# Rescheduling of the expert dot products across the routing windows and half steps, with earlier route hand-off and finer waits at the start of each value group

A Trainium2 kernel in raw Bass, reviewed for correctness before it was run.

## The reference

~~~python
import math
import jax, jax.numpy as jnp
from jax import lax
import numpy as np
D_MODEL = 1024
BATCH = 1
SEQ = 512
DEPTH = 2
DEC_BATCH = 8
DEC_SEQ = 1
PAST_LEN = 2048
PAGE_SIZE = 128
N_MIXERS = 2
N_GMLP = (DEPTH + 1) // 2
N_ATT = DEPTH // 2
CHUNK = 128
GMLP_WIDTH = 2 * D_MODEL
GMLP_GROUPS = 8
GMLP_GROUP_DIM = GMLP_WIDTH // GMLP_GROUPS
N_HEADS = 16
HEAD_DIM = D_MODEL // N_HEADS
N_KV_HEADS = 4
GROUP = N_HEADS // N_KV_HEADS
IDX_HEADS = 8
IDX_DIM = 64
TOPK_MAX = 256
Q_BLOCK = 128
ROPE_THETA = 10000.0
IDX_SCALE = (IDX_DIM ** -0.5) * (IDX_HEADS ** -0.5)
ATT_SIZES = (N_HEADS * HEAD_DIM, N_KV_HEADS * HEAD_DIM, N_KV_HEADS * HEAD_DIM,
             IDX_HEADS * IDX_DIM, IDX_DIM, IDX_HEADS)
ATT_PROJ = sum(ATT_SIZES)
PEER_HEADS = 8
N_KEYS = 128
N_EXPERTS = N_KEYS * N_KEYS
PEER_TOPK = 16
PEER_KEY_DIM = 256
PEER_HALF = PEER_KEY_DIM // 2
PEER_BLOCK = 128
EPS = 1e-6
kernel_name = "gmlp_dsa_peer_hybrid_step"
def _rms(x, g):
    xf = x.astype(jnp.float32)
    y = xf * lax.rsqrt(jnp.mean(xf * xf, axis=-1, keepdims=True) + EPS)
    return (y * g.astype(jnp.float32)).astype(x.dtype)
def _rope(x, pos):
    half = x.shape[-1] // 2
    inv = jnp.exp(-math.log(ROPE_THETA) * jnp.arange(half, dtype=jnp.float32) / half)
    ang = pos.astype(jnp.float32)[:, None] * inv[None, :]
    cos = jnp.cos(ang)[:, None, :]
    sin = jnp.sin(ang)[:, None, :]
    xf = x.astype(jnp.float32)
    x1, x2 = xf[..., :half], xf[..., half:]
    return jnp.concatenate([x1 * cos - x2 * sin, x2 * cos + x1 * sin], axis=-1).astype(x.dtype)
def _gmlp_mix(h, w_in, v_g, w_s, b_s, w_out):
    B, T, _ = h.shape
    uv = h @ w_in
    u, v = uv[..., :GMLP_WIDTH], uv[..., GMLP_WIDTH:]
    v = _rms(v, v_g)
    n_chunks = -(-T // CHUNK)
    pad = n_chunks * CHUNK - T
    vp = jnp.pad(v, ((0, 0), (0, pad), (0, 0))).reshape(B, n_chunks, CHUNK, GMLP_GROUPS, GMLP_GROUP_DIM)
    causal = jnp.tril(jnp.ones((CHUNK, CHUNK), dtype=bool))
    ws = jnp.where(causal, w_s, 0)
    mixed = jnp.einsum('gts,bcsgd->bctgd', ws, vp) + b_s.T[None, None, :, :, None]
    mixed = mixed.reshape(B, n_chunks * CHUNK, GMLP_WIDTH)[:, :T]
    return (u * mixed) @ w_out, v
def _att_project(h, w_in, qn_g, kn_g, ikn_g, pos):
    B, T, _ = h.shape
    p = h @ w_in
    splits = [int(s) for s in np.cumsum(ATT_SIZES)[:-1]]
    q, k, v, qi, ki, wi = jnp.split(p, splits, axis=-1)
    q = _rope(_rms(q.reshape(B, T, N_HEADS, HEAD_DIM), qn_g), pos)
    k = _rope(_rms(k.reshape(B, T, N_KV_HEADS, HEAD_DIM), kn_g), pos)
    v = v.reshape(B, T, N_KV_HEADS, HEAD_DIM)
    qi = _rope(qi.reshape(B, T, IDX_HEADS, IDX_DIM), pos)
    ki = _rope(_rms(ki, ikn_g)[:, :, None, :], pos)[:, :, 0]
    return q, k, v, qi, ki, wi
def _sparse_attend(q, qi, wi, ki_all, q_pos, n_keep, gather_kv):
    B, Tq = q.shape[0], q.shape[1]
    s = jax.nn.relu(jnp.einsum('bthd,bsd->bths', qi, ki_all))
    score = jnp.einsum('bths,bth->bts', s, wi).astype(jnp.float32) * IDX_SCALE
    key_pos = jnp.arange(ki_all.shape[1])
    admissible = key_pos[None, :] <= q_pos[:, None]
    score = jnp.where(admissible[None], score, -jnp.inf)
    _, idx = lax.top_k(score, n_keep)
    sel_ok = idx <= q_pos[None, :, None]
    k_sel, v_sel = gather_kv(idx)
    qg = q.reshape(B, Tq, N_KV_HEADS, GROUP, HEAD_DIM)
    logits = jnp.einsum('bthgd,btnhd->bthgn', qg, k_sel).astype(jnp.float32) * (HEAD_DIM ** -0.5)
    logits = jnp.where(sel_ok[:, :, None, None, :], logits, -jnp.inf)
    prob = jax.nn.softmax(logits, axis=-1).astype(v_sel.dtype)
    o = jnp.einsum('bthgn,btnhd->bthgd', prob, v_sel)
    return o.reshape(B, Tq, N_HEADS * HEAD_DIM)
def _take_rows(a, idx):
    return jax.vmap(lambda ab, ib: ab[ib])(a, idx)
def _att_prompt(h, w_in, qn_g, kn_g, ikn_g, w_out):
    B, S, _ = h.shape
    pos = jnp.arange(S)
    q, k, v, qi, ki, wi = _att_project(h, w_in, qn_g, kn_g, ikn_g, pos)
    n_keep = min(TOPK_MAX, S // 4)
    nb = S // Q_BLOCK
    def gather(idx):
        return _take_rows(k, idx), _take_rows(v, idx)
    def blocks(a):
        return a.reshape((B, nb, Q_BLOCK) + a.shape[2:]).swapaxes(0, 1)
    def one_block(args):
        qb, qib, wib, posb = args
        return _sparse_attend(qb, qib, wib, ki, posb, n_keep, gather)
    o = lax.map(one_block, (blocks(q), blocks(qi), blocks(wi), pos.reshape(nb, Q_BLOCK)))
    o = o.swapaxes(0, 1).reshape(B, S, N_HEADS * HEAD_DIM)
    return o @ w_out, k, v, ki
def _att_sample(h, ck, cv, cik, page_table, w_in, qn_g, kn_g, ikn_g, w_out):
    B, T, _ = h.shape
    pos = PAST_LEN + jnp.arange(T)
    q, k, v, qi, ki, wi = _att_project(h, w_in, qn_g, kn_g, ikn_g, pos)
    n_pages = PAST_LEN // PAGE_SIZE
    ki_past = cik[page_table].reshape(B, n_pages * PAGE_SIZE, IDX_DIM)
    ki_all = jnp.concatenate([ki_past, ki], axis=1)
    n_keep = min(TOPK_MAX, (PAST_LEN + T) // 4)
    def gather(idx):
        is_new = (idx >= PAST_LEN)[..., None, None]
        past = jnp.minimum(idx, PAST_LEN - 1)
        phys = jnp.take_along_axis(page_table, (past // PAGE_SIZE).reshape(B, -1), axis=1).reshape(idx.shape)
        off = past % PAGE_SIZE
        new = jnp.clip(idx - PAST_LEN, 0, T - 1)
        k_sel = jnp.where(is_new, _take_rows(k, new), ck[phys, off])
        v_sel = jnp.where(is_new, _take_rows(v, new), cv[phys, off])
        return k_sel, v_sel
    o = _sparse_attend(q, qi, wi, ki_all, pos, n_keep, gather)
    return o @ w_out, k, v, ki
def _peer(h, w_q, sub_k1, sub_k2, expert_u, expert_v):
    shape = h.shape
    x = h.reshape(-1, D_MODEL)
    n = x.shape[0]
    nb = -(-n // PEER_BLOCK)
    xp = jnp.pad(x, ((0, nb * PEER_BLOCK - n), (0, 0))).reshape(nb, PEER_BLOCK, D_MODEL)
    def one_block(xb):
        q = (xb @ w_q).reshape(PEER_BLOCK, PEER_HEADS, 2, PEER_HALF)
        s1 = jnp.einsum('thd,kd->thk', q[:, :, 0], sub_k1).astype(jnp.float32)
        s2 = jnp.einsum('thd,kd->thk', q[:, :, 1], sub_k2).astype(jnp.float32)
        v1, i1 = lax.top_k(s1, PEER_TOPK)
        v2, i2 = lax.top_k(s2, PEER_TOPK)
        cand = (v1[..., :, None] + v2[..., None, :]).reshape(PEER_BLOCK, PEER_HEADS, PEER_TOPK * PEER_TOPK)
        cand_idx = (i1[..., :, None] * N_KEYS + i2[..., None, :]).reshape(PEER_BLOCK, PEER_HEADS, PEER_TOPK * PEER_TOPK)
        top_s, top_pos = lax.top_k(cand, PEER_TOPK)
        eidx = jnp.take_along_axis(cand_idx, top_pos, axis=-1)
        gate = jax.nn.softmax(top_s, axis=-1)
        u = expert_u[eidx]
        act = jax.nn.gelu(jnp.einsum('thkd,td->thk', u, xb))
        vv = expert_v[eidx]
        return jnp.einsum('thk,thkd->td', (gate * act).astype(vv.dtype), vv)
    y = lax.map(one_block, xp).reshape(-1, D_MODEL)[:n]
    return y.reshape(shape)
def setup_inputs(seed: int = 0) -> dict:
    key = jax.random.key(seed)
    ks = jax.random.split(key, 24)
    n_pages = PAST_LEN // PAGE_SIZE
    n_used = DEC_BATCH * n_pages
    n_pool = (5 * n_used + 3) // 4
    f32 = jnp.float32
    def nrm(k, shape, scale):
        return jax.random.normal(k, shape, f32) * scale
    def gain(k, shape):
        return 1.0 + 0.02 * jax.random.normal(k, shape, f32)
    page_table = jax.random.permutation(ks[0], n_pool)[:n_used].reshape(DEC_BATCH, n_pages).astype(jnp.int32)
    return {
        "x_prompt": nrm(ks[1], (BATCH, SEQ, D_MODEL), 1.0),
        "x_sample": nrm(ks[2], (DEC_BATCH, DEC_SEQ, D_MODEL), 1.0),
        "cache_k": nrm(ks[3], (N_ATT, n_pool, PAGE_SIZE, N_KV_HEADS, HEAD_DIM), 1.0),
        "cache_v": nrm(ks[4], (N_ATT, n_pool, PAGE_SIZE, N_KV_HEADS, HEAD_DIM), 1.0),
        "cache_idx_k": nrm(ks[5], (N_ATT, n_pool, PAGE_SIZE, IDX_DIM), 1.0),
        "page_table": page_table,
        "norm_mix_g": gain(ks[6], (DEPTH, D_MODEL)),
        "norm_ffn_g": gain(ks[7], (DEPTH, D_MODEL)),
        "gmlp_w_in": nrm(ks[8], (N_GMLP, D_MODEL, 2 * GMLP_WIDTH), D_MODEL ** -0.5),
        "gmlp_v_g": gain(ks[9], (N_GMLP, GMLP_WIDTH)),
        "gmlp_w_s": nrm(ks[10], (N_GMLP, GMLP_GROUPS, CHUNK, CHUNK), CHUNK ** -0.5),
        "gmlp_b_s": gain(ks[11], (N_GMLP, GMLP_GROUPS, CHUNK)),
        "gmlp_w_out": nrm(ks[12], (N_GMLP, GMLP_WIDTH, D_MODEL), 0.5 * GMLP_WIDTH ** -0.5),
        "att_w_in": nrm(ks[13], (N_ATT, D_MODEL, ATT_PROJ), D_MODEL ** -0.5),
        "att_q_norm_g": gain(ks[14], (N_ATT, HEAD_DIM)),
        "att_k_norm_g": gain(ks[15], (N_ATT, HEAD_DIM)),
        "att_idx_k_norm_g": gain(ks[16], (N_ATT, IDX_DIM)),
        "att_w_out": nrm(ks[17], (N_ATT, N_HEADS * HEAD_DIM, D_MODEL), (N_HEADS * HEAD_DIM) ** -0.5),
        "peer_w_q": nrm(ks[18], (DEPTH, D_MODEL, PEER_HEADS * PEER_KEY_DIM), D_MODEL ** -0.5),
        "peer_sub_k1": nrm(ks[19], (DEPTH, N_KEYS, PEER_HALF), PEER_HALF ** -0.5),
        "peer_sub_k2": nrm(ks[20], (DEPTH, N_KEYS, PEER_HALF), PEER_HALF ** -0.5),
        "peer_u": nrm(ks[21], (DEPTH, N_EXPERTS, D_MODEL), D_MODEL ** -0.5),
        "peer_v": nrm(ks[22], (DEPTH, N_EXPERTS, D_MODEL), 0.1),
    }
def reference(x_prompt, x_sample, cache_k, cache_v, cache_idx_k, page_table,
              norm_mix_g, norm_ffn_g,
              gmlp_w_in, gmlp_v_g, gmlp_w_s, gmlp_b_s, gmlp_w_out,
              att_w_in, att_q_norm_g, att_k_norm_g, att_idx_k_norm_g, att_w_out,
              peer_w_q, peer_sub_k1, peer_sub_k2, peer_u, peer_v):
    xp, xs = x_prompt, x_sample
    kp_l, vp_l, ip_l, ks_l, vs_l, is_l, cv_l = [], [], [], [], [], [], []
    for layer in range(DEPTH):
        a = layer // N_MIXERS
        hp = _rms(xp, norm_mix_g[layer])
        hs = _rms(xs, norm_mix_g[layer])
        if layer % N_MIXERS == 0:
            op, _ = _gmlp_mix(hp, gmlp_w_in[a], gmlp_v_g[a], gmlp_w_s[a], gmlp_b_s[a], gmlp_w_out[a])
            os_, v_rows = _gmlp_mix(hs, gmlp_w_in[a], gmlp_v_g[a], gmlp_w_s[a], gmlp_b_s[a], gmlp_w_out[a])
            cv_l.append(v_rows)
        else:
            op, kp, vp, ip = _att_prompt(hp, att_w_in[a], att_q_norm_g[a], att_k_norm_g[a],
                                         att_idx_k_norm_g[a], att_w_out[a])
            os_, ksm, vsm, ism = _att_sample(hs, cache_k[a], cache_v[a], cache_idx_k[a], page_table,
                                             att_w_in[a], att_q_norm_g[a], att_k_norm_g[a],
                                             att_idx_k_norm_g[a], att_w_out[a])
            kp_l.append(kp); vp_l.append(vp); ip_l.append(ip)
            ks_l.append(ksm); vs_l.append(vsm); is_l.append(ism)
        xp = xp + op
        xs = xs + os_
        xp = xp + _peer(_rms(xp, norm_ffn_g[layer]), peer_w_q[layer], peer_sub_k1[layer],
                        peer_sub_k2[layer], peer_u[layer], peer_v[layer])
        xs = xs + _peer(_rms(xs, norm_ffn_g[layer]), peer_w_q[layer], peer_sub_k1[layer],
                        peer_sub_k2[layer], peer_u[layer], peer_v[layer])
    new_k_prompt = jnp.stack(kp_l)
    new_v_prompt = jnp.stack(vp_l)
    new_idx_k_prompt = jnp.stack(ip_l)
    new_k_sample = jnp.stack(ks_l)
    new_v_sample = jnp.stack(vs_l)
    new_idx_k_sample = jnp.stack(is_l)
    new_chunk_v_sample = jnp.stack(cv_l)
    return (xp, xs, new_k_prompt, new_v_prompt, new_idx_k_prompt,
            new_k_sample, new_v_sample, new_idx_k_sample, new_chunk_v_sample)
_drawn_inputs = setup_inputs
def setup_inputs(seed=0):
    import zlib
    import numpy as np
    out = dict(_drawn_inputs(seed))
    spreads = {}
    factors = {'norm_ffn_g': 4.304,
     'gmlp_v_g': 2.776,
     'gmlp_b_s': 3.549,
     'att_q_norm_g': 8.0,
     'att_k_norm_g': 2.892}
    for name, (base, spread) in spreads.items():
        noise = np.random.default_rng([zlib.crc32(name.encode()), seed]).standard_normal(out[name].shape)
        drawn = base * np.exp(spread * noise) if base else spread * noise
        out[name] = __import__('jax').numpy.asarray(drawn.astype(out[name].dtype))
    for name, factor in factors.items():
        out[name] = (out[name] * factor).astype(out[name].dtype)
    return out
~~~

## The kernel before

This version passed the check below.

Parts that the change does not touch are left out, as marked.

~~~python
import math
from contextlib import ExitStack
import numpy as np
import concourse.bass as bass
from concourse import mybir
F32 = mybir.dt.float32
F32R = mybir.dt.float32r
BF16 = mybir.dt.bfloat16
U32 = mybir.dt.uint32
I32 = mybir.dt.int32
ALU = mybir.AluOpType
ACT = mybir.ActivationFunctionType
AX = mybir.AxisListType.X
P = 128
D = 1024
KC = D // P
TP, TS = 512, 8
T = TP + TS
HT = T // 2
NB = 5
BLOCK = [(b * P, P) for b in range(4)] + [(TP, TS)]
EPS = 1e-6
WIDTH = 2 * D
VT = WIDTH // P
GROUPS = 8
NHEAD, NKV, HD, IH = 16, 4, 64, 8
PH, NK, TOPK = 8, 128, 16
HTN = 2 * PH
SLOTS = PH * TOPK
TG = 16
ND = 400
D0 = TP - ND
NSG = D0 // TG
NGR = NSG + 1
NDOT = NGR * TOPK
EDGE = 4
PAIRS = EDGE * TOPK + (TOPK - EDGE) * EDGE
NG = ND // TG
NDB = TP // P
SR = PH * TS
RB = 4
GRP = 8
LOW = -3.0e38
PHASES = [("v_in", VT), ("u_in", VT), ("w_out", VT), ("q0", HTN), ("s0", NK), ("y0", NK),
          ("att", 20), ("ao", 8), ("q1", HTN), ("s1", NK), ("y1", NK)]
BASE = {}
N_SLABS = 0
# ... lines 48 to 50 left out
LEN = dict(PHASES)
DVE_TILES = {}
# ... lines 53 to 56 left out
MIX_AFTER = [[]] * 6 + [[0], [1], [2, 3], [4, 5], [6, 7], [8, 9], [10, 11], [12, 13], [14], [15]]
ACT_TILES = {"s0": 0, "s1": NK}
# ... lines 59 to 64 left out
OUTS = {"yT": (P, KC, T), "chunk_v": (TS, WIDTH), "kT": (HD, NKV, T), "vT": (P, 2, T), "kiT": (HD, T)}
TILES = [("ki", 0)] + [("qi", j) for j in range(4)] + [("k", j) for j in range(NKV // 2)] + [
    ("q", j) for j in range(8)] + [("v", j) for j in range(2)]
NT = 17
ATT_SLABS = 20
NORMED = {"ki": 2, "k": 1, "q": 0}
ROPED = {"ki", "k", "q", "qi"}
PAST, PAGES, NPOOL = 2048, 16, 160
SK = PAST + 1
UNIT = 4
NU = PAGES // UNIT
UK = UNIT * P
IDX_SCALE = (HD ** -0.5) * (IH ** -0.5)
KEEP_P, KEEP_S = 128, 256
LANES = P // TS
ITEMS = 4 * NHEAD
DIGITS = 32 // 4 + 3
STEPS = NU * TS
OUT = -1.0e30
SP_SAMPLES = 5
DIGIT_AFTER = [min(3 * k + 5, STEPS - 1) for k in range(DIGITS)]
ROUNDS_FIRST = KEEP_P // 8 - DIGITS
VSLOTS, VPAGES = 3, 2
VSTEPS = PAGES // VPAGES
VSTAGES = 2 * VSTEPS
def build(nc, a, outs, layers=2):
    LAST_L = layers - 1
    stop_slab = N_SLABS if layers == 2 else BASE["att"]
    es = ExitStack()
    with es:
        def sem(name):
            return es.enter_context(nc.semaphore(name))
        START = 16512
# ... lines 98 to 192 left out
        HG = TG // 2
# ... lines 194 to 303 left out
        acc = es.enter_context(nc.psum_tensor("acc", [P, 2, 2, 512], F32))
        misc = es.enter_context(nc.psum_tensor("misc", [P, 4, 512], F32))
        log_bank = [acc[:, 0, 0], acc[:, 0, 1], misc[:, 3]]
        act_d = [nc.dram_tensor(f"act_d{l}", [NK // 4, P, 4, ND], F32).ap() for l in range(2)]
        gate_d = [nc.dram_tensor(f"gate_d{l}", [NK // GRP, P, NG, GRP, TG], F32).ap() for l in range(2)]
        route_d = [nc.dram_tensor(f"route_d{l}", [D0, 3, PH, TOPK], F32).ap() for l in range(2)]
# ... lines 310 to 373 left out
                "k": lambda j: k_two[:, j, :], "v": lambda j: vA[:, j, :], "q": lambda j: qA[:, j, :]}
        oS_tok_done, oS_turned = sem("oS_tok_done"), sem("oS_turned")
        ra_done, ra_used, rrms_done, rrms_used = sem("ra_done"), sem("ra_used"), sem("rrms_done"), sem("rrms_used")
        block = es.enter_context(nc.Block())
        HALVES = ND // HG
        ROUTE_SLABS = [20, 20, 16, 16]
        HALF_STEPS = 16
        SLAB0 = [0, 20, 56, 88]
        SCORE_STEPS = [4, 7, 10, 13]
        LAST_STEPS = range(SLAB0[3] + ROUTE_SLABS[3] + HALF_STEPS, SLAB0[3] + ROUTE_SLABS[3] + HALF_STEPS + HALVES - 3 * HALF_STEPS)
        OPS = 2 * NDOT
        N_STORED = [(NG + 1) // 2, NG // 2]
        def half_slab(h):
            b, r = divmod(h, HALF_STEPS)
            return LAST_STEPS[r] if b == 3 else SLAB0[b + 1] + ROUTE_SLABS[b + 1] + r
        WINDOW_DOTS = [16, 8, 8, 8]
        STEP_DOTS = [1, 2, 1, 2, 1, 1, 2, 1, 2, 1, 2, 1, 2, 2, 1, 2]
        TURN_STEP = 5
        assert sum(STEP_DOTS[:TURN_STEP + 1]) == TOPK // 2 and sum(STEP_DOTS) == TOPK + TOPK // 2
        at_slab = [6 + i for i in range(WINDOW_DOTS[0])]
        for b in range(1, NDB):
            lead = 11 if b == 1 else 2
            at_slab += [SLAB0[b] + lead + i * (ROUTE_SLABS[b] - lead - 1) // WINDOW_DOTS[b] for i in range(WINDOW_DOTS[b])]
            for r, n in enumerate(STEP_DOTS):
                at_slab += [SLAB0[b] + ROUTE_SLABS[b] + r] * n
        TAIL_DOTS = NDOT - len(at_slab)
        assert TAIL_DOTS == TOPK
        at_slab += [LAST_STEPS[-1] + i // 3 for i in range(TAIL_DOTS)]
        def values_by(n):
            return min(NDOT, ((n + 1) * 12 + 10) // 11)
        at_slab += [NK + n for n in range(NK) for _ in range(values_by(n) - (values_by(n - 1) if n else 0))]
        FETCH_AT = [5] * RB + at_slab[:-RB]
        FETCH_AT = [n if i < TOPK else max(n, 28) for i, n in enumerate(FETCH_AT)]
        assert len(FETCH_AT) == OPS
        GROUP_END = [next(n for n in range(NK) if values_by(n) >= (g + 1) * TOPK) for g in range(NGR)]
        assert GROUP_END[-1] + 5 <= NK - 6
        N_CONST = 10
        N_ATT = 14
        @block.sync
        def _(sp):
            def load(n, r):
                sp.dma_start(raw[r][:], a["slabs"][n].rearrange("p (c m) -> p c m", c=KC)).then_inc(
                    raw_loaded[r], 16)
            sp.dma_start(x[:, 0:4], a["xT"][:, 0:4]).then_inc(x_first, 16)
            sp.dma_start(x[:, 4:8], a["xT"][:, 4:8]).then_inc(x_loaded, 16)
            for r in range(4):
                load(r, r)
            sp.dma_start(ident[:], a["ident"]).then_inc(loaded, 16)
            sp.dma_start(iota[:], a["iota"]).then_inc(loaded, 16)
            sp.dma_start(vgain[:], a["vgain"].partition_broadcast(P)).then_inc(loaded, 16)
            sp.dma_start(mbias[:].rearrange("p g t -> p (g t)"), a["mbias"].partition_broadcast(P)).then_inc(loaded, 16)
# ... lines 425 to 439 left out
            def peer_loads(l, last):
                q0 = BASE[f"s{l}"] // 4
                H0 = l * 2 * NG
                done = [0]
                def step(q, r):
                    next_load(q + (q0 + 1), r)
                    n = q * 4 + r
                    sp.wait_ge(acc_free_act, n + (l * NK + 3))
                    sp.dma_start(act_d[l][q][:, r, :], gelu[:, r % 2, :]).then_inc(act_stored[r % 2], 16)
                def steps(count):
                    with sp.Fori(done[0] // 4, (done[0] + count) // 4, 1) as q:
                        for r in range(4):
                            step(q, r)
                    done[0] += count
                def store_gates(chunk, cpar, taken):
                    sp.wait_ge(gate_taken, taken)
                    sp.dma_start(gate_d[l][:, :, chunk].rearrange("j p g t -> p j (g t)"),
                                 gout[cpar][:].rearrange("p (j g) t -> p j (g t)", g=GRP)).then_inc(gate_stored[cpar], 16)
                steps(24)
                sp.wait_ge(route_done, l * NDB + 1)
                sp.dma_start(route_d[l], route[0:D0]).then_inc(route_stored, 16)
                sp.wait_ge(route_stored, 16 * (l + 1))
                for h in range(PH):
                    for k in range(3):
                        sp.dma_start(routeP[h * TG:(h + 1) * TG, :, k],
                                     route_d[l][:, k, h].rearrange("(g t) s -> t g s", t=TG)).then_inc(
                            routeP_loaded, 16)
                for b in range(1, NDB):
                    steps(SLAB0[b] + ROUTE_SLABS[b] - done[0])
                    q1 = done[0] // 4
                    with sp.Fori(q1, q1 + HALF_STEPS // 4, 1) as q:
                        for r in range(4):
                            step(q, r)
                            if r % 2:
                                half = q * 4 + (HALF_STEPS * (b - 1) - 4 * q1 + r + H0)
                                store_gates(q * 2 + (HALF_STEPS * (b - 1) // 2 - 2 * q1 + r // 2), r // 2, half * 2 + 4)
                    done[0] += HALF_STEPS
                for n in range(done[0], done[0] + 4):
                    step(n // 4, n % 4)
# ... lines 479 to 481 left out
                done[0] += 4
                steps(NK - done[0])
                loads(BASE[f"s{l}"] + NK + 4, last)
            def page(b, u, j):
# ... lines 486 to 509 left out
            if layers == 2:
# ... lines 511 to 522 left out
                for k in range(STEPS):
                    if k < 4 or k % 2 == 0:
                        load_unit(k)
                sp.wait_ge(ik_used, STEPS + 1)
# ... lines 527 to 536 left out
        def _(pe):
            def slab(n, r, par, m_hi, m_lo, start=True, stop=True, free=None, made=None):
                pe.wait_ge(hi_done, n + 1)
                pe.wait_ge(lo_done, n + 1)
                if free is not None:
                    pe.wait_ge(*free)
                for c in range(KC):
                    if made is not None:
                        made(c)
                    for w, m in ((w_hi[r], m_hi), (w_hi[r], m_lo), (w_lo[r], m_hi)):
                        for half in range(2):
                            last = pe.matmul(acc[:, par, half, 0:HT], w[:, c, :],
                                             m(c)[:, half * HT:(half + 1) * HT],
                                             start=start and c == 0 and w is w_hi[r] and m is m_hi,
                                             stop=stop and c == KC - 1 and w is w_lo[r])
                last.then_inc(slab_done, 1)
            def dense(n, r, par, m_hi, m_lo, free, made=None):
                pe.wait_ge(hi_done, n + 1)
                pe.wait_ge(lo_done, n + 1)
                pe.wait_ge(*free)
                for c in range(KC):
                    for w, m in ((w_hi[r], m_hi), (w_hi[r], m_lo), (w_lo[r], m_hi)):
                        last = pe.matmul(acc[:, 0, par, 0:ND], w[:, c, :], m(c),
                                         start=c == 0 and w is w_hi[r] and m is m_hi,
                                         stop=c == KC - 1 and w is w_lo[r])
                last.then_inc(slab_done, 1)
            def sums(k):
                pe.wait_ge(ssum_done, (k + 1) * (KC - 1))
                for half in range(2):
                    last = pe.matmul(misc[:, half, 0:HT], ones[:], ssum[:, half * HT:(half + 1) * HT],
                                     start=True, stop=True)
                last.then_inc(sumsq_done, 1)
            def normed(k):
                def made(c):
                    pe.wait_ge(xg_lo_done, k * KC + c + 1)
                return made
            hh = lambda c: h_hi[:, c, :]
            hl = lambda c: h_lo[:, c, :]
# ... lines 575 to 577 left out
            def turn_v_tile(n, par):
                for b, (t0, w) in enumerate(BLOCK):
                    last = pe.transpose(misc[0:w, 2 * par + b // 4, (b % 4) * P:(b % 4 + 1) * P],
                                        vT[:, par, t0:t0 + w], ident[:])
                last.then_inc(vtr_done, 1)
            def v_steps(n, first):
                for r in range(4):
                    slab(n + r, r, r % 2, hh, hl, free=(acc_free_dve, n + r + 1),
                         made=normed(0) if first and r == 0 else None)
                    if first and r == 1:
                        sums(0)
                        pe.wait_ge(loaded, 16 * N_CONST)
                    if not (first and r == 0):
                        m = n + r - 1
                        pe.wait_ge(acc_free_dve, m + 3)
                        if not first or r >= 3:
                            pe.wait_ge(vtok_done, m - 1)
                        turn_v_tile(m, (r + 1) % 2)
# ... lines 596 to 618 left out
            def out_steps(m, first=False):
                for par in range(2):
                    for kh in range(2):
                        slab(m * 2 + (BASE["w_out"] + 2 * par + kh), 2 * par + kh, par,
                             lambda c: g_hi[:, kh * KC + c, :], lambda c: g_lo[:, kh * KC + c, :],
                             start=kh == 0, stop=kh == 1,
                             free=(acc_free_dve, m + (DVE_TILES["w_out"] + par + 1)) if kh == 0 else None,
                             made=(lambda c: pe.wait_ge(g_lo_done, kh * KC + c + 1)) if first and par == 0 else None)
            out_steps(0, True)
            with pe.Fori(2, 8, 2) as m:
                out_steps(m)
            def linear(phase, k=None):
                m_hi, m_lo = (hh, hl) if k is None else (gh, gl)
                def steps(i, made=None):
                    for r in range(4):
                        slab(i + (BASE[phase] + r), r, r % 2, m_hi, m_lo,
# ... lines 635 to 641 left out
            def peer(l):
# ... lines 643 to 671 left out
                H0 = l * 2 * NG
                pe.wait_ge(acc_free_dve, DVE_TILES[f"q{l}"] + HTN + 2)
                pe.wait_ge(subk_loaded, 16 * (l + 1))
                pe.wait_ge(qS_done, l + 1)
# ... lines 676 to 678 left out
                last.then_inc(s_sc_done, 1)
                def group_h(g):
                    n = P if g else SR
                    pe.wait_ge(hS_done, l * NGR + g + 1)
# ... lines 683 to 687 left out
                def scores(b, pair):
                    B = l * NDB + b
# ... lines 690 to 704 left out
                def turn_route(b):
                    B = l * NDB + b
# ... lines 707 to 721 left out
                s_only(2)
                group_h(0)
                s_only(17)
                scores(1, 0)
                s_only(2)
                scores(1, 1)
                s_only(3)
                turn_route(0)
                s_only(4)
                group_h(1)
                s_only(SLAB0[1] + ROUTE_SLABS[1] - done[0])
                for b in range(1, NDB):
                    turn_route(b)
                    if b == 1:
                        pe.wait_ge(score_taken, 4 * (l * NDB + 2))
                    for r in range(HALF_STEPS):
                        s_slab(0, done[0])
                        done[0] += 1
                        if r == TURN_STEP:
                            group_h(2 * b)
                        if r == HALF_STEPS - 1:
                            group_h(2 * b + 1)
                        gates(H0 + HALF_STEPS * (b - 1) + r, r % 2)
                        if r in SCORE_STEPS and b + 1 < NDB:
                            if r == SCORE_STEPS[0]:
                                pe.wait_ge(slotT_done, l * NDB + b + 1)
                            quarter_scores(b + 1, SCORE_STEPS.index(r))
                    if b + 1 < NDB:
                        s_only(ROUTE_SLABS[b + 1])
                for r, n in enumerate(LAST_STEPS):
                    s_slab(0, n)
                    gates(H0 + 3 * HALF_STEPS + r, r % 2)
                done[0] += len(LAST_STEPS)
                s_only(NK - done[0])
                def group_y(g):
                    n, sel, w = (P, sel_p, TG) if g else (SR, sel_t, TS)
                    pe.wait_ge(v_out_done, l * NGR + g + 1)
                    if g:
                        pe.wait_ge(s_y_added, l * NGR + g)
                    for c in range(KC):
                        last = pe.matmul(misc[:, 2, c * w:(c + 1) * w], v_out[0:n, c * P:(c + 1) * P], sel[:],
                                         start=True, stop=True)
                    last.then_inc(s_y_done, 1)
                base = BASE[f"y{l}"]
                W0 = l * NK
                def y_group(j, par):
                    for c in range(GRP):
                        n = j * GRP + c
                        m_hi = lambda k: y_hi[par][:, k, 0:ND]
                        m_lo = lambda k: y_lo[par][:, k, 0:ND]
                        if c == 0:
                            pe.wait_ge(y_lo_done, j * GRP + (W0 + GRP))
                        dense(j * GRP + (base + c), c % 4, c % 2, m_hi, m_lo,
                              free=(acc_free_dve, j * GRP + (DVE_TILES[f"y{l}"] + c + 1)))
                        if n - 3 in GROUP_END:
                            group_y(GROUP_END.index(n - 3))
                for j in range(NK // GRP):
                    y_group(j, j % 2)
            def attention():
                base = BASE["att"]
                norm_at = [0]
                n_rot = [0]
                D0 = DVE_TILES["att"]
                def after(s):
                    kind, j = TILES[s]
                    par = s % 2
                    if kind not in ROPED:
                        return
                    pe.wait_ge(traw_done, n_rot[0] + 1)
# ... lines 791 to 803 left out
                for s in range(NT):
                    slab(base + s, s % 4, s % 2, hh, hl, free=(acc_free_dve, D0 + s + 1),
                         made=normed(2) if s == 0 else None)
                    if s == 0:
                        sums(2)
# ... lines 809 to 971 left out
        def _(act):
# ... lines 973 to 1066 left out
            for s in range(16):
                ahead(BASE["w_out"] // 4 + s // 4, s % 4)
                if s % 2 and s >= 3:
                    c = (s - 3) // 2
                    act.wait_ge(acc_free_dve, DVE_TILES["w_out"] + c + 3)
                    gained(1, c)
                    square(1, c)
            act.wait_ge(acc_free_dve, DVE_TILES["w_out"] + KC + 2)
            gained(1, KC - 1)
            square(1, KC - 1)
            queries(0, 1)
            def peer(l):
# ... lines 1079 to 1101 left out
                J = NK // GRP
# ... lines 1103 to 1115 left out
                def hi_part(j, c, par):
                    act.wait_ge(y_mult, j * GRP + (W0 + c + 1))
                    act.activation(y_hi[par][:, c, 0:ND], abuf[par][:, c, :], ACT.Copy).then_inc(y_hi_done, 1)
                act.wait_ge(s_sc_done, l + 1)
                act.activation(scS[0:SR], acc[0:SR, 0, 1, 0:2 * P].rearrange("p (s i) -> p s i", s=2),
                               ACT.Copy).then_inc(s_sc_taken, 1)
                def take_scores(b, first, last):
                    B = l * NDB + b
# ... lines 1124 to 1133 left out
                def take_route(b):
# ... lines 1135 to 1140 left out
                    act.wait_ge(act_step, step.at)
                    act.activation(gateT[:, lo - D0:t0 + P - D0], misc[:, 2, 2 * P + lo - t0:3 * P], ACT.Copy).then_inc(
                        slotT_done, 1)
                take_scores(0, 0, 4)
# ... lines 1145 to 1178 left out
                def group_out(g):
                    n = P if g else SR
                    act.wait_ge(rows_used, l * OPS + NDOT + (g + 1) * TOPK)
                    if g:
                        act.wait_ge(s_y_done, l * NGR + g)
                    v_sum = acc[0:n, 1] if g % 2 else misc[0:n, 0:2]
                    act.activation(v_out[0:n].rearrange("p (k d) -> p k d", k=2), v_sum, ACT.Copy).then_inc(v_out_done, 1)
                for n in range(done[0], NK):
# ... lines 1187 to 1197 left out
                    for c in range(2 * (n - NK + 4), 2 * (n - NK + 4) + 2):
                        if c >= 0:
                            hi_part(0, c, 0)
                act.wait_ge(rows_used, l * OPS + NDOT)
                act.activation(dots[0:SR, 0], dots[0:SR, 0], ACT.Gelu_apprx_tanh).then_inc(dot_act_done, 1)
                act.activation(dots[:, 1:NGR], dots[:, 1:NGR], ACT.Gelu_apprx_tanh).then_inc(dot_act_done, 1)
                yq0 = BASE[f"y{l}"] // 4
                for j in range(J):
                    par = j % 2
                    if j + 2 < J:
                        act.wait_ge(y_lo_done, W0 + (j + 1) * GRP)
                    for c in range(GRP):
                        n = j * GRP + c
# ... lines 1211 to 1218 left out
                        if l < LAST_L and n >= NK - 4:
                            act.wait_ge(acc_free_dve, DVE_TILES[f"y{l}"] + n - 2 + 3)
                            for i in range(3) if n == NK - 4 else range(c - 2, c - 1):
                                square(2, i)
                        if n - 1 in GROUP_END:
                            group_out(GROUP_END.index(n - 1))
            def attention():
# ... lines 1226 to 1252 left out
                for s in range(NT):
# ... lines 1254 to 1260 left out
                    if TILES[s][0] in NORMED:
                        act.wait_ge(traw_done, sum(k in ROPED for k, _ in TILES[:s]) + 1)
                        act.activation(sqh[s % 2][:].rearrange("p (h t) -> p h t", h=2), acc[:, s % 2, :, 0:HT],
                                       ACT.Square).then_inc(sqh_done, 1)
# ... lines 1265 to 1370 left out
                for s in range(8):
                    ahead(BASE["ao"] // 4 + s // 4, s % 4)
                    if s >= 2:
                        act.wait_ge(acc_free_dve, DVE_TILES["ao"] + s - 2 + 3)
                        gained(3, s - 2)
                        square(3, s - 2)
                for c in range(6, KC):
                    act.wait_ge(acc_free_dve, DVE_TILES["ao"] + c + 3)
                    gained(3, c)
                    square(3, c)
            peer(0)
            if layers == 2:
                act.wait_ge(acc_free_dve, DVE_TILES["att"] - 2 + 3)
                square(2, 6)
                act.wait_ge(acc_free_dve, DVE_TILES["att"] + 2)
                for c in range(KC):
                    gained(2, c)
# ... lines 1388 to 1392 left out
        def _(dve):
# ... lines 1394 to 1445 left out
            def take_u(f):
                n = BASE["u_in"] + f
                dve.wait_ge(slab_done, n + 1)
                dve.tensor_tensor(halves(u[:, f, :]), acc[:, n % 2, :, 0:HT], halves(rstd[:]),
                                  ALU.mult).then_inc(acc_free_dve, 1)
                dve.wait_ge(acc_free_dve, DVE_TILES["u_in"] + f + 3)
            take_u(0)
            take_u(1)
# ... lines 1454 to 1486 left out
            for m in range(8):
                dve.wait_ge(slab_done, BASE["w_out"] + 2 * m + 2)
                dve.tensor_tensor(halves(x[:, m, :]), halves(x[:, m, :]), acc[:, m % 2, :, 0:HT], ALU.add).then_inc(
                    acc_free_dve, 1)
                dve.wait_ge(acc_free_dve, DVE_TILES["w_out"] + m + 3)
                if m:
                    gained(1, m - 1)
# ... lines 1494 to 1508 left out
            def top16(values, scratch, w, best, where, n, between):
                for k in range(n):
                    dve.max(best(k)[:, 0:8], values(k)).then_inc(dve_step, step.up())
                dve.wait_ge(dve_step, step.at)
                between()
# ... lines 1514 to 1518 left out
                for k in range(n):
                    dve.max(best(k)[:, 8:16], scratch(k)).then_inc(dve_step, step.up())
                dve.wait_ge(dve_step, step.at)
                between()
# ... lines 1523 to 1526 left out
            def chosen(w, heads, values, scratch, kv, ki, kf, sums, sums2, tv, tp, td, rw, rwf, place, pick, out,
# ... lines 1528 to 1553 left out
                dve.scalar_tensor_tensor(rwf[0:w, 3], rwf[0:w, 1], float(-(TOPK - EDGE)), rwf[0:w, 0], ALU.add,
                                         ALU.max).then_inc(dve_step, step.up())
                dve.wait_ge(dve_step, step.at)
                dve.tensor_copy(place[0:w, 0], rwf[0:w, 3]).then_inc(dve_step, step.up())
# ... lines 1558 to 1562 left out
                dve.scalar_tensor_tensor(place[0:w, 1], rwf[0:w, 1], float(-EDGE * (TOPK - EDGE)), rwf[0:w, 0], ALU.add,
                                         ALU.max).then_inc(dve_step, step.up())
                dve.wait_ge(dve_step, step.at)
                between()
# ... lines 1567 to 1589 left out
            def routing(l, b, between):
                B = l * NDB + b
                dve.wait_ge(score_taken, 4 * (B + 1))
                if b == 0:
                    dve.tensor_copy(count_row, iota[:]).then_inc(dve_step, step.up())
                def route_turned():
                    if B:
# ... lines 1597 to 1628 left out
            def value(l, i):
                g, k = divmod(i, TOPK)
                n = P if g else SR
                u = l * OPS + NDOT + i
                v_sum = acc[0:n, 1] if g % 2 else misc[0:n, 0:2]
                if k == 0 and g >= 2:
# ... lines 1635 to 1640 left out
                    dve.wait_ge(rows_used, u)
                    dve.scalar_tensor_tensor(v_sum, row, weights[0:n, g, k:k + 1], v_sum, ALU.mult, ALU.add).then_inc(
                        rows_used, 1)
            def group_add(l, g):
                dve.wait_ge(s_y_done, l * NGR + g + 1)
                t0, w = ((g - 1) * TG, TG) if g else (TP, TS)
                dve.tensor_tensor(x[:, :, t0:t0 + w], x[:, :, t0:t0 + w],
                                  misc[:, 2, 0:KC * w].rearrange("p (c t) -> p c t", c=KC), ALU.add).then_inc(
                    s_y_added, 1)
            def one_hots(half, t0, par, first):
                if not first:
                    dve.wait_ge(gate_mm, half * 2 - 2)
                dve.tensor_tensor(hot1[par][:], count_row.unsqueeze(1).to_broadcast([P, HG, P]),
                                  idxT[:, 0, t0:t0 + HG].unsqueeze(2).to_broadcast([P, HG, P]), ALU.is_equal)
                for t in range(HG):
                    last = dve.tensor_scalar(hot_gate[par][:, t, :], iota[:], idxT[:, 1, t0 + t:t0 + t + 1],
                                             gateT[:, t0 + t:t0 + t + 1], ALU.is_equal, ALU.mult)
                last.then_inc(hot_done, 1)
            def peer(l):
                if l:
                    dve.wait_ge(kv_out, 48)
                else:
                    dve.wait_ge(vout, 16)
                q_tiles(l)
                H0 = l * 2 * NG
                dve.wait_ge(acc_free_dve, DVE_TILES[f"q{l}"] + HTN + 2)
                dve.tensor_copy(qS[:].rearrange("p s (h t) -> p s h t", h=PH),
                                qT[:, :, TP:T].rearrange("p (h s) t -> p s h t", s=2)).then_inc(qS_done, 1)
                group_rows(l, 0)
                done = [0]
                def next_dot():
                    dot(l, done[0])
                    done[0] += 1
                for b in range(NDB):
                    B = l * NDB + b
                    last_dot = done[0] + WINDOW_DOTS[b]
                    hook = [0]
                    def between():
                        hook[0] += 1
                        if b == 1 and hook[0] == 5:
                            dve.wait_ge(routeP_loaded, 16 * 3 * PH * (l + 1))
                            dve.scalar_tensor_tensor(expertP[:], routeP[:, :, 0], float(NK), routeP[:, :, 1], ALU.mult,
                                                     ALU.add).then_inc(expertP_done, 1)
                        elif done[0] < last_dot and (b != 1 or hook[0] > 7):
                            next_dot()
                    if b == 0:
                        sample_routing(l)
                    routing(l, b, between)
                    while done[0] < last_dot:
                        next_dot()
                    if b == 0:
                        dve.wait_ge(s_gate_done, l + 1)
                        shares(SR, 1, routeS, gsumS).then_inc(dve_step, step.up())
                        continue
                    for r in range(HALF_STEPS):
                        for _ in range(STEP_DOTS[r]):
                            next_dot()
                        if r == 0:
                            dve.wait_ge(slotT_done, B + 1)
                        h = HALF_STEPS * (b - 1) + r
                        one_hots(H0 + h, h * HG, h % 2, H0 + h < 2)
                for h in range(3 * HALF_STEPS, HALVES):
                    one_hots(H0 + h, h * HG, h % 2, False)
                while done[0] < NDOT:
                    next_dot()
                W0 = l * NK
                J = NK // GRP
                def weigh(j, c):
                    par = j % 2
                    if j == 0:
                        if c == 0:
                            dve.wait_ge(first_loaded, 48 * (l + 1))
                    elif c == 0:
                        dve.wait_ge(group_loaded[par], 128 * (l * (J // 2 - 1 + par) + j // 2 + par))
                    dve.tensor_tensor(abuf[par][:, c, :].rearrange("p (n t) -> p n t", t=TG),
                                      abuf[par][:, c, :].rearrange("p (n t) -> p n t", t=TG),
                                      gbuf[par][:, :, c, :], ALU.mult).then_inc(y_mult, 1)
                def low_part(j, c):
                    par = j % 2
                    dve.wait_ge(y_hi_done, W0 + j * GRP + c + 1)
                    dve.tensor_tensor(y_lo[par][:, c, 0:ND], abuf[par][:, c, :], y_hi[par][:, c, 0:ND].bitcast(F32),
                                      ALU.subtract).then_inc(y_lo_done, 1)
                def weight_low(n):
                    r = n % 4
# ... lines 1725 to 1737 left out
                for n in range(NK):
# ... lines 1739 to 1750 left out
                    dve.wait_ge(slab_done, BASE[f"y{l}"] + n + 1)
                    dve.wait_ge(acc_free_dve, DVE_TILES[f"y{l}"] + n + 2 - GRP + 1)
                    dve.tensor_tensor(x[:, c, D0:TP], x[:, c, D0:TP], acc[:, 0, c % 2, 0:ND],
                                      ALU.add).then_inc(acc_free_dve, 1)
                    if l < LAST_L and n >= NK - 3:
                        dve.wait_ge(acc_free_dve, DVE_TILES[f"y{l}"] + n + 3)
                        if n < NK - 1:
                            for i in range(2 * (n - NK + 3) + 1, 2 * (n - NK + 3) + 3):
                                add_square(2, i)
            def attention():
# ... lines 1761 to 1774 left out
                def after(s):
# ... lines 1776 to 1785 left out
                    dve.tensor_tensor(halves(rb[:]), acc[:, par, :, 0:HT], halves(sinT[:]), ALU.mult).then_inc(
                        acc_free_dve, 1)
                    dve.wait_ge(acc_free_dve, DVE_TILES["att"] + s + 3)
                    dve.wait_ge(ra_done, n + 1)
                    if kind in NORMED:
# ... lines 1791 to 1801 left out
                for s in range(NT):
# ... lines 1803 to 1822 left out
                    if kind not in ROPED:
                        dve.tensor_tensor(halves(dest[kind](j)), src, halves(rstdA[:]), ALU.mult).then_inc(
                            acc_free_dve, 1)
                        dve.wait_ge(acc_free_dve, DVE_TILES["att"] + s + 3)
                        dve.sem_inc(rope_done, 1)
                after(NT - 1)
# ... lines 1829 to 1871 left out
                def select_round():
                    for b in range(1, 4):
                        dve.max(m8[:, b - 1, :], idxs[:, b, 0:(b + 1) * P]).then_inc(dve_step, step.up())
                    dve.wait_ge(dve_step, step.at)
                    for b in range(1, 4):
# ... lines 1877 to 1934 left out
                dve.tensor_tensor_reduce(out=logits[:], in0=logits[:], in1=score[:], scale=1.0, scalar=LOW,
                                         op0=ALU.add, op1=ALU.max, accum_out=smx[:, 0:1]).then_inc(
                    dve_step, step.up())
                dve.wait_ge(dve_step, step.at)
# ... lines 1939 to 1979 left out
                for m in range(8):
                    dve.wait_ge(slab_done, BASE["ao"] + m + 1)
                    dve.tensor_tensor(halves(x[:, m, :]), halves(x[:, m, :]), acc[:, m % 2, :, 0:HT], ALU.add).then_inc(
                        acc_free_dve, 1)
                    dve.wait_ge(acc_free_dve, DVE_TILES["ao"] + m + 3)
                    if m:
                        gained(3, m - 1)
# ... lines 1987 to 1992 left out
            if layers == 2:
                dve.wait_ge(acc_free_dve, DVE_TILES["att"] + 2)
                attention()
                peer(1)
        @block.gpsimd
        def _(pool):
# ... lines 1999 to 2015 left out
            def peer(l):
# ... lines 2017 to 2032 left out
                def low_part(j, c):
                    par = j % 2
                    pool.wait_ge(y_hi_done, l * NK + j * GRP + c + 1)
                    pool.tensor_tensor(y_lo[par][:, c, 0:ND], abuf[par][:, c, :], y_hi[par][:, c, 0:ND].bitcast(F32),
                                       ALU.subtract).then_inc(y_lo_done, 1)
                fetched = 0
                for n in range(2 * NK):
# ... lines 2040 to 2049 left out
            if layers == 2:
                pool.wait_ge(acc_free_dve, DVE_TILES["att"] + 2)
                for dst, src in ((cosT, "cos"), (sinT, "sin"), (rot, "rot"), (headones, "headones"), (again, "again"),
                                 (cbias, "cbias"), (sel8, "sel8"), (e64, "e64"), (e8, "e8"), (lanes, "lanes"),
# ... lines 2054 to 2112 left out
                pool.wait_ge(kv_out, 48)
            pool.wait_ge(acc_free_dve, DVE_TILES[f"y{LAST_L}"] + NK + 2)
            pool.dma_start(outs["yT"], x[:]).then_inc(stored, 16)
            pool.wait_ge(stored, 16)
# ... lines 2117 to 2126 left out
def rotary():
# ... lines 2128 to 2135 left out
    return np.tile(np.cos(ang), (4, 1)).astype(f), np.tile(np.sin(ang), (4, 1)).astype(f), swap
def layout(i, layers=2):
# ... lines 2138 to 2153 left out
    arrays = {
# ... lines 2155 to 2167 left out
        "sel_t": np.tile(np.eye(TS, dtype=f), (PH, 1)),
        "sel_p": np.tile(np.eye(TG, dtype=f), (PH, 1)),
# ... lines 2170 to 2173 left out
    if layers == 2:
        cos, sin, swap = rotary()
        g = np.stack([np.tile(np.asarray(i[n])[0], 2) for n in ("att_q_norm_g", "att_k_norm_g", "att_idx_k_norm_g")], 1)
# ... lines 2177 to 2186 left out
        arrays |= {
# ... lines 2188 to 2191 left out
            "sel8": np.tile(np.eye(IH, dtype=f), (1, TS)),
# ... lines 2193 to 2203 left out
def kernel(**inputs):
# ... lines 2205 to 2208 left out
    a = {n: nc.dram_tensor(f"{n}_in", v.shape, mybir.dt.from_np(v.dtype), kind="ExternalInput").ap()
         for n, v in arrays.items()}
    outs = {n: nc.dram_tensor(f"{n}_out", s, F32, kind="ExternalOutput").ap() for n, s in OUTS.items()}
# ... lines 2212 to 2220 left out
~~~

## The change

The change spreads the 128 dot products of each PEER layer over the routing windows and gate steps with a separate table per block, and turns the token groups where each previous group ends. The route of block 0 is stored four slabs earlier, so the expert indices are ready sooner. The gate one-hots read `count_row` instead of `iota`. In the value phase TensorE waits for the low parts chunk by chunk, so the first dense slab of a group can start before all eight chunks are ready.

~~~diff
--- before.py
+++ after.py
@@ -385,26 +385,29 @@
         N_STORED = [(NG + 1) // 2, NG // 2]
         def half_slab(h):
             b, r = divmod(h, HALF_STEPS)
             return LAST_STEPS[r] if b == 3 else SLAB0[b + 1] + ROUTE_SLABS[b + 1] + r
-        WINDOW_DOTS = [16, 8, 8, 8]
-        STEP_DOTS = [1, 2, 1, 2, 1, 1, 2, 1, 2, 1, 2, 1, 2, 2, 1, 2]
-        TURN_STEP = 5
-        assert sum(STEP_DOTS[:TURN_STEP + 1]) == TOPK // 2 and sum(STEP_DOTS) == TOPK + TOPK // 2
-        at_slab = [6 + i for i in range(WINDOW_DOTS[0])]
+        WINDOW_DOTS = [16, 12, 16, 12]
+        STEP_DOTS = [None,
+                     [0, 2, 2, 0, 1, 1, 2, 1, 1, 2, 1, 1, 2, 1, 1, 2],
+                     [0, 1, 2, 1, 1, 2, 1, 1, 2, 1, 1, 2, 1, 0, 2, 2],
+                     [0, 1, 2, 1, 2, 1, 2, 2, 1, 2, 2, 0, 1, 2, 1, 2]]
+        TURN_AFTER = {(1, 2): 2, (1, 15): 3, (2, 0): 4, (2, 12): 5, (3, 0): 6, (3, 10): 7}
+        at_slab = [8, 10, 10, 11, 12, 13, 14, 15, 16, 18, 19, 19, 20, 20, 20, 21]
         for b in range(1, NDB):
-            lead = 11 if b == 1 else 2
+            lead = 12 if b == 1 else 2
             at_slab += [SLAB0[b] + lead + i * (ROUTE_SLABS[b] - lead - 1) // WINDOW_DOTS[b] for i in range(WINDOW_DOTS[b])]
-            for r, n in enumerate(STEP_DOTS):
+            for r, n in enumerate(STEP_DOTS[b]):
+                if (b, r) in TURN_AFTER and r:
+                    assert len(at_slab) + n == TURN_AFTER[b, r] * TOPK
                 at_slab += [SLAB0[b] + ROUTE_SLABS[b] + r] * n
         TAIL_DOTS = NDOT - len(at_slab)
-        assert TAIL_DOTS == TOPK
         at_slab += [LAST_STEPS[-1] + i // 3 for i in range(TAIL_DOTS)]
         def values_by(n):
             return min(NDOT, ((n + 1) * 12 + 10) // 11)
         at_slab += [NK + n for n in range(NK) for _ in range(values_by(n) - (values_by(n - 1) if n else 0))]
         FETCH_AT = [5] * RB + at_slab[:-RB]
-        FETCH_AT = [n if i < TOPK else max(n, 28) for i, n in enumerate(FETCH_AT)]
+        FETCH_AT = [n if i < TOPK else max(n, 28) if i < NDOT else max(n, NK - 1) for i, n in enumerate(FETCH_AT)]
         assert len(FETCH_AT) == OPS
         GROUP_END = [next(n for n in range(NK) if values_by(n) >= (g + 1) * TOPK) for g in range(NGR)]
         assert GROUP_END[-1] + 5 <= NK - 6
         N_CONST = 10
@@ -454,9 +457,9 @@
                 def store_gates(chunk, cpar, taken):
                     sp.wait_ge(gate_taken, taken)
                     sp.dma_start(gate_d[l][:, :, chunk].rearrange("j p g t -> p j (g t)"),
                                  gout[cpar][:].rearrange("p (j g) t -> p j (g t)", g=GRP)).then_inc(gate_stored[cpar], 16)
-                steps(24)
+                steps(20)
                 sp.wait_ge(route_done, l * NDB + 1)
                 sp.dma_start(route_d[l], route[0:D0]).then_inc(route_stored, 16)
                 sp.wait_ge(route_stored, 16 * (l + 1))
                 for h in range(PH):
@@ -554,8 +557,10 @@
                 pe.wait_ge(hi_done, n + 1)
                 pe.wait_ge(lo_done, n + 1)
                 pe.wait_ge(*free)
                 for c in range(KC):
+                    if made:
+                        made(c)
                     for w, m in ((w_hi[r], m_hi), (w_hi[r], m_lo), (w_lo[r], m_hi)):
                         last = pe.matmul(acc[:, 0, par, 0:ND], w[:, c, :], m(c),
                                          start=c == 0 and w is w_hi[r] and m is m_hi,
                                          stop=c == KC - 1 and w is w_lo[r])
@@ -736,12 +741,10 @@
                         pe.wait_ge(score_taken, 4 * (l * NDB + 2))
                     for r in range(HALF_STEPS):
                         s_slab(0, done[0])
                         done[0] += 1
-                        if r == TURN_STEP:
-                            group_h(2 * b)
-                        if r == HALF_STEPS - 1:
-                            group_h(2 * b + 1)
+                        if (b, r) in TURN_AFTER:
+                            group_h(TURN_AFTER[b, r])
                         gates(H0 + HALF_STEPS * (b - 1) + r, r % 2)
                         if r in SCORE_STEPS and b + 1 < NDB:
                             if r == SCORE_STEPS[0]:
                                 pe.wait_ge(slotT_done, l * NDB + b + 1)
@@ -768,12 +771,13 @@
                     for c in range(GRP):
                         n = j * GRP + c
                         m_hi = lambda k: y_hi[par][:, k, 0:ND]
                         m_lo = lambda k: y_lo[par][:, k, 0:ND]
-                        if c == 0:
-                            pe.wait_ge(y_lo_done, j * GRP + (W0 + GRP))
+                        def low_made(k):
+                            pe.wait_ge(y_lo_done, j * GRP + (W0 + k + 1))
                         dense(j * GRP + (base + c), c % 4, c % 2, m_hi, m_lo,
-                              free=(acc_free_dve, j * GRP + (DVE_TILES[f"y{l}"] + c + 1)))
+                              free=(acc_free_dve, j * GRP + (DVE_TILES[f"y{l}"] + c + 1)),
+                              made=low_made if c == 0 else None)
                         if n - 3 in GROUP_END:
                             group_y(GROUP_END.index(n - 3))
                 for j in range(NK // GRP):
                     y_group(j, j % 2)
@@ -1652,9 +1656,9 @@
                     dve.wait_ge(gate_mm, half * 2 - 2)
                 dve.tensor_tensor(hot1[par][:], count_row.unsqueeze(1).to_broadcast([P, HG, P]),
                                   idxT[:, 0, t0:t0 + HG].unsqueeze(2).to_broadcast([P, HG, P]), ALU.is_equal)
                 for t in range(HG):
-                    last = dve.tensor_scalar(hot_gate[par][:, t, :], iota[:], idxT[:, 1, t0 + t:t0 + t + 1],
+                    last = dve.tensor_scalar(hot_gate[par][:, t, :], count_row, idxT[:, 1, t0 + t:t0 + t + 1],
                                              gateT[:, t0 + t:t0 + t + 1], ALU.is_equal, ALU.mult)
                 last.then_inc(hot_done, 1)
             def peer(l):
                 if l:
@@ -1676,13 +1680,13 @@
                     last_dot = done[0] + WINDOW_DOTS[b]
                     hook = [0]
                     def between():
                         hook[0] += 1
-                        if b == 1 and hook[0] == 5:
+                        if b == 1 and hook[0] == 3:
                             dve.wait_ge(routeP_loaded, 16 * 3 * PH * (l + 1))
                             dve.scalar_tensor_tensor(expertP[:], routeP[:, :, 0], float(NK), routeP[:, :, 1], ALU.mult,
                                                      ALU.add).then_inc(expertP_done, 1)
-                        elif done[0] < last_dot and (b != 1 or hook[0] > 7):
+                        elif done[0] < last_dot and (b != 1 or hook[0] > 5):
                             next_dot()
                     if b == 0:
                         sample_routing(l)
                     routing(l, b, between)
@@ -1692,9 +1696,9 @@
                         dve.wait_ge(s_gate_done, l + 1)
                         shares(SR, 1, routeS, gsumS).then_inc(dve_step, step.up())
                         continue
                     for r in range(HALF_STEPS):
-                        for _ in range(STEP_DOTS[r]):
+                        for _ in range(STEP_DOTS[b][r]):
                             next_dot()
                         if r == 0:
                             dve.wait_ge(slotT_done, B + 1)
                         h = HALF_STEPS * (b - 1) + r
~~~

## The check

The check is the build for the chip, then a run in the instruction-level simulator with its race detector on. The run must end, and the outputs must be finite and agree with the reference within bounds. The ways it can end:

A. it passes
B. a data race: two accesses to the same memory (SBUF, PSUM or DRAM) that nothing orders, a PSUM bank conflict among them
C. a semaphore race: a wait that different increments can meet, or an increment or clear that is not ordered with a wait and can change what the wait sees
D. deadlock or hang: instructions wait on each other for ever, whether the build finds the cycle, the simulator stops, or the run times out
E. NaN or inf turns up in an output or on the way
F. wrong values: finite, but they differ from the reference by more than the check allows
G. a read of memory that was never written or still holds another tile's data, or an access out of bounds
H. the build refuses the kernel: no space, an operand or instruction that the hardware rules do not allow, or a check of the builder such as low-precision accumulation
I. the chip stops the program with an error

## The review, before the run

**Dot counts.** The windows sum to 16+12+16+12 = 56. The steps sum to 20+20+22 = 62. That makes 118, and `TAIL_DOTS` is 10, so `at_slab` has 128 entries before the value part and `len(FETCH_AT) == OPS` holds.

The turn points reach 32, 48, 80 and 112, as the asserts demand. At (2,0) and (3,0) the windows end on 64 and 96. Each `group_h(g)` therefore stands where group g-1 is finished, and the first dot of group g comes in a later step or window. `one_hots` needs only the gates of two halves before, so the PE wait in `group_h` closes no cycle. Safe.

**Fetch order.** `at_slab` never decreases: 8..21, 32..38, 41..55, 58..70, 73..87, 90..101, 105..119, 121..124. Raising the value fetches to 127 keeps that. Every dot row is fetched by step 122, before the tail needs it.

**SP.** `steps(20)` loads slabs through 23. PE needs no later slab before `turn_route(0)`, and rows 0..15 are fetched by step 19. The next call runs 40-20 = 20 steps, a multiple of four. A hang would need ACT's hidden work for block 0 to sit after step 20. The dot times suggest it does not.

**routeP.** The `routeP_loaded` wait at hook 3 is earlier than before, so it protects `route` at least as well.

**`count_row`.** The preceding `hot1` instruction already reads it in every half. PE waits on `hot_done` before it can turn the next route. Same values, same shape, safe.

**`y_lo_done`.** Both DVE and Pool increment it. Per-chunk counts are sound if one engine makes a whole group and the groups are ordered. DVE taking group 0 and Pool the rest fits the code, but the calls are not shown. The closure binds the right `j`. `low_part` waits on `y_hi_done`, so the low count also covers the high part.

**Handover of `acc[:, 0, 0]` from the s phase to the y phase. This deserves the least trust.**
- `dense` writes `acc[:, 0, par, 0:ND]`. By all appearances the s slabs use the same two banks, so s slab 126 leaves its result in bank 0 and s slab 127 in bank 1. ACT reads them for GELU and counts `acc_free_act`.
- y slab 0 writes bank 0 again. Its `free` is `(acc_free_dve, ... DVE_TILES[...] + c + 1)`, and DVE drained no s slab, so that value was reached in the query phase. No `acc_free_act` wait stands between `s_only(NK - done[0])` and the first y slab.
- Before the change the wait for `W0 + GRP` covered this. Count 8 needs `hi_part(0, 7)`, which ACT issues in iteration n = 127, after its reads of slabs 126 and 127.
- Now the first matmul needs only `W0 + 1`, that is `hi_part(0, 0)`. By `range(2 * (n - NK + 4), ...)` ACT issues it at n = 124. The GELU of slab 126 precedes only `hi_part(0, 4)`.
- The chunk matmuls k = 0..3 of y slab 0 therefore have no edge from ACT's read of slab 126. s slab 127 proves only that slab 125 was read. `hi_done` for y slab 0 should come from ACT around step 124.
- `lo_done` would help only if its hidden producer ran after the later high parts, which would defeat the purpose of the change.
- y slab 1 is safe, because slab 0 ends after count 8.

By time ACT probably reads before PE gets there, so the numbers could be right. A race detector that follows waits should still report a TensorE write against a ScalarE read of one PSUM bank. The Trainium skill's PSUM page says that such accesses must be kept apart by semaphores per bank and quadrant.

Chances: A 0.20, B 0.61, C 0.07, D 0.07, E 0.01, F 0.02, G 0.01, H 0.01, I 0.00.

Forecast: B.

## The result

The version failed with a data race.

~~~text
PsumBankConflict: PSUM bank conflict (core 0): PE WRITE(acc) and the earlier Activation READ(acc) both use PSUM bank 0, partitions 0-31, and nothing orders them: the earlier instruction is Activation instruction #562 and engine PE is only synchronized with Activation instructions through #561. Two engines may not access one 2048-byte PSUM bank within the same 32-partition quadrant at the same time, reads included and whether or not their bytes overlap (here partitions 0-127 on Activation and 0-127 on PE): the bank is one single-ported RAM per partition and the hardware does not arbitrate. On trn2 the NEFF runs to completion and NRT reports TRAINIUM_NC_ERROR_TYPE_PSUM_COLLISION (NRT_EXEC_COMPLETED_WITH_ERR, code 1004), a colliding read can return corrupted data and a colliding Activation or DVE write is mostly dropped; measured for every pairing of a PE write, an Activation read or write and a DVE read or write in one block, clean across quadrants and across banks. Order the two with a semaphore wait, or put them on different banks. (neuron-cc's scheduler fences such pairs, in a pass concourse does not run; Tile serializes the accesses to each PSUM bank.)
Prior Instruction I-25402 : ACT Activation wait:S[act_stored0]>=1024 out=[dt.float32@gelu_121_set:[[800, 128], [1, 400]]] in=[dt.float32@acc_set:[[2048, 128], [1, 400]], 0, 1, 0] func=ActivationFunctionType.Gelu_apprx_tanh  update:S[acc_free_act]++1
Current Instruction I-10546 :  PE Matmult wait:S[y_lo_done]>=1 out=[dt.float32@acc_set:[[2048, 128], [1, 400]]] in=[dt.float32r@y_hi0_148_set:[[3200, 128], [1, 400]], dt.float32r@w_hi0_61_set:[[1024, 128], [1, 128]]] start_tensor_calc=True stop_tensor_calc=False tile_size=(128, 128) tile_position=(0, 0) 
~~~

## The repair

A later version passed the same check. Against the failing version:

~~~diff
--- before.py
+++ after.py
@@ -766,18 +766,20 @@
                                          start=True, stop=True)
                     last.then_inc(s_y_done, 1)
                 base = BASE[f"y{l}"]
                 W0 = l * NK
                 def y_group(j, par):
                     for c in range(GRP):
                         n = j * GRP + c
                         m_hi = lambda k: y_hi[par][:, k, 0:ND]
                         m_lo = lambda k: y_lo[par][:, k, 0:ND]
+                        if j == 0 and c < 2:
+                            pe.wait_ge(acc_free_act, l * NK + NK + c + 1)
                         def low_made(k):
                             pe.wait_ge(y_lo_done, j * GRP + (W0 + k + 1))
                         dense(j * GRP + (base + c), c % 4, c % 2, m_hi, m_lo,
                               free=(acc_free_dve, j * GRP + (DVE_TILES[f"y{l}"] + c + 1)),
                               made=low_made if c == 0 else None)
                         if n - 3 in GROUP_END:
                             group_y(GROUP_END.index(n - 3))
                 for j in range(NK // GRP):
                     y_group(j, j % 2)
~~~

## Why

**The fault.** The handover of PSUM bank 0 from the s phase to the y phase lost its only ordering.

ACT reads each s slab out of `acc` for GELU. Its increment appears in the tool's line, `update:S[acc_free_act]++1`. The y phase then writes the same bank through `dense`, as `acc[:, 0, par, 0:ND]`. For c = 0 this is `acc[:, 0, 0]`, the bank 0 that the message names.

The wait that `dense` makes before writing is on the other counter, `free=(acc_free_dve, ...)`. DVE does not drain the s slabs, so that counter says nothing about ACT's reads. No `acc_free_act` wait stands between `s_only(NK - done[0])` and the first y slab.

**Why the old code was ordered.** At c = 0 it waited for `W0 + GRP`, which is 8 in layer 0. The eighth low part follows `hi_part(0, 7)`. By `range(2 * (n - NK + 4), 2 * (n - NK + 4) + 2)`, ACT issues chunks 0 and 1 at n = 124, 2 and 3 at 125, 4 and 5 at 126, 6 and 7 at 127. Count 8 therefore covered the GELU reads of slabs 126 and 127 without naming them, if the GELU of slab n stands in trip n ahead of that trip's high parts; those lines are not shown.

**What the change left.** `low_made(k)` waits for `W0 + k + 1`, so the first matmul needs only count 1. The tool prints exactly that: `wait:S[y_lo_done]>=1`, `start_tensor_calc=True`, operands `y_hi0` and `w_hi0`. This is layer 0, j = 0, c = 0, k = 0. Count 1 reaches back to `hi_part(0, 0)` at n = 124.

By the waits shown, chunks 0 to 3 thus carry no edge from the GELU of slab 126. Chunk 4 does, provided the GELU stands before the high parts in its trip.

**Which read it is.** SP's `step` waits for `n + (l * NK + 3)` before it stores tile n, so `acc_free_act` appears to start at 2 and to reach n + 3 after tile n. The printed `act_stored0>=1024` fits tile 126 if that semaphore also starts one completion up: 63 earlier stores on even steps give 1008, plus 16. PE was synchronised through Activation instruction #561, the one just before this GELU. Which PE wait carried that is not settled.

**The repair.** `pe.wait_ge(acc_free_act, l * NK + NK + c + 1)` asks for 129 at c = 0 in layer 0. By the count above, that is the increment made by the GELU of slab 126 itself. In layer 1 it asks for 257, which is the same tile there. This is a real edge from the reader to the writer, so it cures the fault and does not merely silence the check.

The condition `j == 0` is enough. Later groups reuse banks that DVE drained, and `acc_free_dve` does count those.

At c = 1 the line asks for 130, the GELU of slab 127. On the order above it is redundant: PE has already passed count 8 inside slab 0, which stands behind `hi_part(0, 7)`. It makes the handover explicit and does no harm. No run separates the two waits.

The repair keeps the dot tables, `TURN_AFTER`, `steps(20)`, `count_row`, the fetch schedule and the chunk waits themselves. That version passed, so none of these was a fault that this check sees.

## On a chip

It could do harm if PE reached the first dense matmul while ACT was still reading slab 126. The Trainium skill's PSUM page and the tool message say that the hardware does not arbitrate: the run completes with status 1004 and the read can return wrong data. Whether the two would overlap in time was not run; PE has s slab 127 to do in between, so on many runs ACT may already have finished.

## The review in hindsight

The forecast was right, and so was the place. The deciding step compared what the old wait implied with what the new one implies: count 8 stood behind `hi_part(0, 7)` at n = 127, while "Now the first matmul needs only `W0 + 1`". It also asked which counter guards the bank, and saw that `acc_free_dve` never counts the s slabs. Engine, bank and first matmul match the message, and slab 126 fits its semaphore count.

One detail is looser than it reads. The review placed the `hi_done` for y slab 0 "around step 124", but the tool has PE synchronised up to the Activation instruction directly before the GELU. Some edge from ACT to PE may therefore lie later than that step. The conclusion does not depend on it, because the edge still falls one instruction short.

## What to carry to other kernels

Before loosening a wait, list everything it ordered, not only the buffer it is named after. Here a wait on a late product of ACT also covered ACT's earlier PSUM reads.

When two phases share a PSUM bank and a 32-partition quadrant of it but are drained by different engines, the first writes of the new phase need an edge from the old drainer's last reads, for example by a wait on its counter or through a chain of waits that can be named. A free counter of the new phase's drainer may already be satisfied, as it was here, and does not by itself show that the old reads are done.
